# A change to a kernel

A Trainium2 kernel in Tile. Each change is traced through the code before it is run; then its result is given, and at the end why.

## The inputs

From the reference program:

~~~python
D_MODEL = 1024
BATCH = 1
SEQ = 1024
DEPTH = 1
CHUNK = 64
Q_BLOCK = 128
PLE_DIM = 256
ROPE_THETA = 10000.0
DA_HEADS = 4
DA_QK_DIM = 64
DA_V_DIM = 128
DA_QK_W = DA_HEADS * 2 * DA_QK_DIM
DA_V_W = DA_HEADS * DA_V_DIM
ML_HEADS = 4
ML_DIM = 128
ML_W = ML_HEADS * ML_DIM
ML_CONV = 4
D_FF = 2816
FF_CONV = 3
EPS = 1e-6
IN_SIZES = (DA_QK_W, DA_QK_W, DA_V_W, 2 * ML_W, ML_W, ML_W, 2 * ML_HEADS, D_MODEL, D_MODEL)
N_IN = DA_QK_W * 2 + DA_V_W + 2 * ML_W + ML_W + ML_W + 2 * ML_HEADS + 2 * D_MODEL
kernel_name = "diffattn_mlstm_gated_hybrid_block"
_first_inputs = setup_inputs
_narrow_inputs = setup_inputs
~~~

The reference program's inputs, by name, type and shape:

~~~text
x: float32 [1, 1024, 1024]
p: float32 [1, 1, 1024, 256]
norm1_g: float32 [1, 1024]
w_in: float32 [1, 1024, 5640]
b_if: float32 [1, 8]
conv_m_w: float32 [1, 4, 1024]
lam_q1: float32 [1, 64]
lam_k1: float32 [1, 64]
lam_q2: float32 [1, 64]
lam_k2: float32 [1, 64]
da_norm_g: float32 [1, 128]
ml_norm_g: float32 [1, 128]
w_ya: float32 [1, 512, 1024]
w_yb: float32 [1, 512, 1024]
w_o: float32 [1, 1024, 1024]
norm2_g: float32 [1, 1024]
w_up: float32 [1, 1024, 5632]
conv_f_w: float32 [1, 3, 2816]
conv_f_b: float32 [1, 2816]
w_down: float32 [1, 2816, 1024]
w_ple: float32 [1, 256, 1024]
w_pg: float32 [1, 1024, 1024]
final_g: float32 [1024]
~~~

## The kernel

This version passes the check below. Parts that the changes do not touch are left out, as marked.

~~~python
import math
from contextlib import ExitStack
import numpy as np
import concourse.bass as bass
import concourse.tile as tile
from concourse import mybir
from concourse._compat import with_exitstack
F32 = mybir.dt.float32
F32R = mybir.dt.float32r
AF = mybir.ActivationFunctionType
ALU = mybir.AluOpType
AX = mybir.AxisListType
PSUM = bass.MemoryType.PSUM
DRAM = bass.MemoryType.DRAM
P = 128
D = 1024
S = 1024
HALF = 512
KD = D // P
NTB = S // P
H = 4
CHUNK = 64
PLE = 256
D_FF = 2816
NFF = D_FF // P
PLE_TOK = 384
FF_GROUPS = (2, 2, 2, 2, 2, 1)
PLE_EARLY = 4
OUT_ORDER = (0, 4, 1, 5, 2, 6, 3, 7)
EPS = 1e-6
LAM_INIT = 0.8 - 0.6 * math.exp(-0.3 * 0)
NEG = -3.0e38
MASKED = -1.0e30
T_Q, T_K, T_VA, T_QM, T_KM, T_VM, T_OM, T_GA, T_GB = 0, 4, 8, 12, 16, 20, 24, 28, 36
_VEC_COLS = {}
# ... lines 36 to 43 left out
N_VEC = _vec_n
@with_exitstack
def block_kernel(ctx: ExitStack, tc: tile.TileContext, a: dict, out: bass.AP):
    nc = tc.nc
    PE, ACT, DVE, POOL, SP = nc.tensor, nc.scalar, nc.vector, nc.gpsimd, nc.sync
    cst = ctx.enter_context(tc.tile_pool(name="cst", bufs=1))
    wp = ctx.enter_context(tc.tile_pool(name="wp", bufs=3))
    xp = ctx.enter_context(tc.tile_pool(name="xp", bufs=16))
    ps_ctx = ExitStack()
    pools = {}
    def psum_phase(tag, **bufs):
        ps_ctx.close()
        pools.clear()
        for kind, n in bufs.items():
            pools[kind] = ps_ctx.enter_context(tc.tile_pool(name=f"ps_{kind}_{tag}", bufs=n, space=PSUM))
    psum_phase("a", acc=2, mid=2, big=2)
    drp = ctx.enter_context(tc.tile_pool(name="drp", bufs=1, space=DRAM))
    vec = cst.tile([P, N_VEC], F32, tag="vec", name="vec")
    SP.dma_start(out=vec, in_=a["vecs"])
    ident = cst.tile([P, P], F32, tag="ident", name="ident")
    SP.dma_start(out=ident, in_=a["ident"])
    ones = cst.tile([P, P], F32, tag="ones", name="ones")
    DVE.memset(ones, 1.0)
    mhalf = cst.tile([P, NTB], F32, tag="mhalf", name="mhalf")
    DVE.memset(mhalf, -0.5)
    def v(name, i=0, n=1):
        lo = _VEC_COLS[name][0] + i
        return vec[:, lo:lo + n]
    def acc(name):
        return pools["acc"].tile([P, HALF], F32, tag="acc", name=name)
    def mid(name):
        if "mid" not in pools:
            return acc(name)
        return pools["mid"].tile([P, HALF], F32, tag="mid", name=name)
    def big(name):
        return pools["big"].tile([P, S], F32, tag="big", name=name)
    def half_slice(half):
        return slice(half * HALF, (half + 1) * HALF)
    def split(hi, lo, src, scale=None, lo_eng=None):
        if scale is None:
            ACT.activation(out=hi, in_=src, func=AF.Copy)
            (lo_eng or DVE).tensor_tensor(out=lo, in0=src, in1=hi.bitcast(F32), op=ALU.subtract)
        else:
            ACT.activation(out=hi, in_=src, func=AF.Copy, scale=scale)
            DVE.scalar_tensor_tensor(
                out=lo, in0=src, scalar=scale, in1=hi.bitcast(F32), op0=ALU.mult, op1=ALU.subtract)
    def load_w(dram, nk, cols=P, lo_eng=None):
        pieces = []
        k0 = 0
        while k0 < nk:
            n = min(4, nk - k0)
            wf = wp.tile([P, 4, P], F32, tag="wf", name="wf")
            wh = wp.tile([P, 4, P], F32R, tag="wh", name="wh")
            wl = wp.tile([P, 4, P], F32R, tag="wl", name="wl")
# ... lines 98 to 103 left out
    def gemm_part(w, rhs, c, ps):
        n = len(w)
        for k in range(n):
            wh, wl = w[k]
            xh, xl = rhs[k]
            PE.matmul(ps, wh, xh[:, c], start=(k == 0), stop=False)
            PE.matmul(ps, wh, xl[:, c], start=False, stop=False)
            PE.matmul(ps, wl, xh[:, c], start=False, stop=(k == n - 1))
        return ps
    def gemm(w, rhs, name, evict, wide=False):
        pw = big(name) if wide else None
        for half in range(2):
            c = half_slice(half)
            evict(half, c, gemm_part(w, rhs, c, pw[:, c] if wide else acc(name)))
    def rms_cols(ss, dst, tbs, name):
        pcol = mid(f"pcol_{name}")
        n = len(tbs)
        for i, tb in enumerate(tbs):
            PE.matmul(pcol[:, i:i + 1], ss[:, i * P:(i + 1) * P], ones[:, 0:1], start=True, stop=True)
        ms = cst.tile([P, NTB], F32, tag="rms_ms", name="ms")
        DVE.tensor_scalar(out=ms[:, :n], in0=pcol[:, :n], scalar1=1.0 / D, scalar2=EPS, op0=ALU.mult, op1=ALU.add)
        POOL.tensor_tensor(out=dst[:, tbs[0]:tbs[0] + n], in0=ms[:, :n], in1=mhalf[:, :n], op=ALU.pow)
    def rms_bcast(cols, tbs, dst, name):
        for q in range(0, len(tbs), 4):
            pbc = mid(f"pbc_{name}")
            for i, tb in enumerate(tbs[q:q + 4]):
                dg = cst.tile([P, P], F32, tag="rms_dg", name="dg", bufs=2)
                DVE.tensor_scalar(out=dg, in0=ident, scalar1=cols[:, tb:tb + 1], scalar2=None, op0=ALU.mult)
                PE.matmul(pbc[:, i * P:(i + 1) * P], ones, dg, start=True, stop=True)
            n = len(tbs[q:q + 4])
            ACT.activation(out=dst[:, q * P:(q + n) * P], in_=pbc[:, :n * P], func=AF.Copy)
    def sumsq(ss, src, first, pool, n=S, eng=POOL):
        if first:
            ACT.activation(out=ss, in_=src, func=AF.Square)
        else:
            sq = pool.tile([P, n], F32, tag="sq", name="sq")
            ACT.activation(out=sq, in_=src, func=AF.Square)
            eng.tensor_tensor(out=ss, in0=ss, in1=sq, op=ALU.add)
    ALL_TB = list(range(NTB))
    rstd = cst.tile([P, S], F32, tag="rstd", name="rstd1")
    rcol = cst.tile([P, NTB], F32, tag="rcol", name="rcol")
    first = {t: load_w(a["w_in"][t], KD, lo_eng=DVE) for t in (T_Q, T_K)}
    xg = []
    with tc.tile_pool(name="ld", bufs=3) as ld:
        ss = ld.tile([P, S], F32, tag="ss", name="ss1", bufs=1)
        for k in range(KD):
            xt = ld.tile([P, S], F32, tag="xt", name="xt", bufs=6)
            SP.dma_start(out=xt, in_=a["xT"][k * P:(k + 1) * P, :])
            hi = xp.tile([P, S], F32R, tag="X", name="xh")
            lo = xp.tile([P, S], F32R, tag="X", name="xl")
            DVE.tensor_scalar(out=hi, in0=xt, scalar1=v("g1", k), scalar2=None, op0=ALU.mult)
            DVE.scalar_tensor_tensor(out=lo, in0=xt, scalar=v("g1", k), in1=hi.bitcast(F32),
                                     op0=ALU.mult, op1=ALU.subtract)
            sumsq(ss, xt, k == 0, ld, eng=DVE if k >= KD - 2 else POOL)
            xg.append((hi, lo))
# ... lines 159 to 165 left out
    def z_tile(t, name, evict):
        if t in ahead:
            for half, ps in enumerate(ahead.pop(t)):
                evict(half, half_slice(half), ps)
        else:
            gemm(load_w(a["w_in"][t], KD), xg, name, evict, wide=t == T_VA)
    def tok_tile(t, tmp, pool, tag, width, name, bufs):
        tk = pool.tile([P, NTB, width], F32, tag=tag, name=name, bufs=bufs)
        def evict(half, c, ps):
            fm = tmp()
            DVE.tensor_tensor(out=fm[:, c], in0=ps, in1=rstd[:, c], op=ALU.mult)
            pt = mid("pt")
            for i in range(4):
                PE.transpose(pt[:, i * P:(i + 1) * P], fm[:, (half * 4 + i) * P:(half * 4 + i + 1) * P], ident)
            ACT.activation(
                out=tk[:, half * 4:half * 4 + 4, 0:P],
                in_=pt.rearrange("p (a b) -> p a b", a=4), func=AF.Copy)
        z_tile(t, f"ps_{name}", evict)
        return tk
    mg = cst.tile([P, 3, 32], F32, tag="mg", name="mg")
    bc_d = drp.tile([2, 32, P], F32, tag="bc_d", name="bc_d")
    def mlstm_gates(at):
        small = at.tile([P, HALF], F32, tag="sw", name="gsmall", bufs=1)
        wgf = small[:, 0:64].rearrange("p (k g) -> p k g", k=KD)
        SP.dma_start(out=wgf, in_=a["w_g"])
        wg = at.tile([P, S], F32R, tag="qk", name="wg", bufs=NQK)
# ... lines 192 to 194 left out
        g16 = at.tile([16, S], F32, tag="raw", name="g16", bufs=2)
# ... lines 196 to 209 left out
        DVE.tensor_tensor(out=gl, in0=pgv[:, :, 0:8], in1=gl, op=ALU.add)
# ... lines 211 to 213 left out
        rows_t = at.tile([32, S], F32, tag="raw", name="rows", bufs=2)
# ... lines 215 to 220 left out
        DVE.tensor_scalar(out=ig, in0=pr[0:32, 0:P], scalar1=v("bi")[0:32], scalar2=None, op0=ALU.add)
        DVE.tensor_scalar(out=fx, in0=pr[0:32, P:2 * P], scalar1=v("bf")[0:32], scalar2=None, op0=ALU.add)
        y, z, z2, pz = rows[2:6]
        DVE.scalar_tensor_tensor(out=y, in0=fx, scalar=-1.0, in1=fx, op0=ALU.mult, op1=ALU.max)
        ACT.activation(out=y, in_=y, func=AF.Exp, scale=-1.0)
        DVE.tensor_scalar(out=z, in0=y, scalar1=2.0, scalar2=None, op0=ALU.add)
        DVE.reciprocal(out=z, in_=z)
        DVE.tensor_tensor(out=z, in0=z, in1=y, op=ALU.mult)
        DVE.tensor_tensor(out=z2, in0=z, in1=z, op=ALU.mult)
        DVE.tensor_scalar(out=pz, in0=z2, scalar1=1.0 / 15.0, scalar2=None, op0=ALU.mult)
        for d in (13, 11, 9, 7, 5, 3):
            DVE.scalar_tensor_tensor(out=pz, in0=pz, scalar=1.0 / d, in1=z2, op0=ALU.add, op1=ALU.mult)
        DVE.scalar_tensor_tensor(out=pz, in0=pz, scalar=1.0, in1=z, op0=ALU.add, op1=ALU.mult)
        DVE.tensor_scalar(out=fx, in0=fx, scalar1=0.0, scalar2=None, op0=ALU.min)
        DVE.scalar_tensor_tensor(out=fx, in0=pz, scalar=-2.0, in1=fx, op0=ALU.mult, op1=ALU.add)
        b, u, ml = rows[2], rows[0], rows[3]
        DVE.tensor_tensor_scan(out=b, data0=ones[0:32, :], data1=fx, initial=0.0, op0=ALU.mult, op1=ALU.add)
        DVE.tensor_tensor(out=u, in0=ig, in1=b, op=ALU.subtract)
        DVE.tensor_tensor_scan(out=ml, data0=u, data1=u, initial=NEG, op0=ALU.max, op1=ALU.max)
        pl = mid("pl")
# ... lines 241 to 243 left out
        DVE.tensor_copy(out=el, in_=pl[0:1, 0:64])
# ... lines 245 to 252 left out
        mpc = at.tile([32, 1], F32, tag="cc", name="mpc", bufs=3)
        DVE.tensor_copy(out=mpc, in_=pc[0:32, 0:1])
        nm_, bm, wi, em, wk = rows[4], rows[5], rows[1], rows[5], rows[2]
        DVE.tensor_scalar(out=nm_, in0=ml, scalar1=mpc, scalar2=-1.0, op0=ALU.max, op1=ALU.mult)
        DVE.tensor_tensor(out=bm, in0=b, in1=nm_, op=ALU.subtract)
        ACT.activation(out=wi, in_=nm_, func=AF.Exp, bias=mpc)
        ACT.activation(out=em, in_=bm, func=AF.Exp, scale=-1.0)
# ... lines 260 to 267 left out
    vmp = vmp_ctx.enter_context(tc.tile_pool(name="vmp", bufs=4, side="right"))
    aop_ctx = ExitStack()
    aop = aop_ctx.enter_context(tc.tile_pool(name="aop", bufs=5, side="right"))
    NQK = 9
    aos = []
    with tc.tile_pool(name="att", bufs=1) as at:
        sc_ = at.tile([P, 256], F32, tag="raw", name="lamv", bufs=2)
        SP.dma_start(out=sc_, in_=a["lam"].partition_broadcast(P))
        tab_c = at.tile([P, S], F32, tag="tabc", name="tab_c")
        tab_s = at.tile([P, S], F32, tag="tabs", name="tab_s")
        SP.dma_start(out=tab_c, in_=a["rope_c"])
        SP.dma_start(out=tab_s, in_=a["rope_s"])
        lp = at.tile([P, 2, 64], F32, tag="oh", name="lp", bufs=2)
        lr = at.tile([P, 2], F32, tag="lr", name="lr")
        lv = sc_.rearrange("p (m two d) -> p m two d", m=2, two=2)
        DVE.tensor_tensor(out=lp, in0=lv[:, :, 0, :], in1=lv[:, :, 1, :], op=ALU.mult)
        DVE.tensor_reduce(out=lr, in_=lp, axis=AX.X, op=ALU.add)
        ACT.activation(out=lr, in_=lr, func=AF.Exp)
        neglam = at.tile([P, 1], F32, tag="neglam", name="neglam")
        DVE.tensor_tensor(out=neglam, in0=lr[:, 1:2], in1=lr[:, 0:1], op=ALU.subtract)
        DVE.tensor_scalar(out=neglam, in0=neglam, scalar1=-LAM_INIT, scalar2=None, op0=ALU.add)
        def raw_tile(name="raw"):
            return at.tile([P, S], F32, tag="raw", name=name, bufs=2)
        UP, DN = slice(0, 64), slice(64, 128)
        def qk_tile(name):
            return at.tile([P, S], F32R, tag="qk", name=name, bufs=NQK)
        def rope_evict(scale, split_parts):
            raw = raw_tile()
            def evict(half, c, ps):
                sw = at.tile([P, HALF], F32, tag="sw", name="sw", bufs=1)
                r = raw[:, c]
                DVE.scalar_tensor_tensor(out=r, in0=ps, scalar=scale, in1=rstd[:, c], op0=ALU.mult, op1=ALU.mult)
                for g in range(4):
                    o = g ^ 1
                    SP.dma_start(out=sw[g * 32:(g + 1) * 32, :], in_=raw[o * 32:(o + 1) * 32, c])
                POOL.tensor_tensor(out=r, in0=r, in1=tab_c[:, c], op=ALU.mult)
                DVE.tensor_tensor(out=sw, in0=sw, in1=tab_s[:, c], op=ALU.mult)
                DVE.tensor_tensor(out=r, in0=r, in1=sw, op=ALU.add)
                split_parts(raw, c)
            return evict
        def sub(out, in0, in1, eng=DVE):
            eng.tensor_tensor(out=out, in0=in0, in1=in1.bitcast(F32), op=ALU.subtract)
        def make_q(h):
            q0, q1 = qk_tile("q0"), qk_tile("q1")
            def parts(rt, c):
                ACT.activation(out=q0[UP, c], in_=rt[UP, c], func=AF.Copy)
                ACT.activation(out=q1[DN, c], in_=rt[DN, c], func=AF.Copy)
                sub(q0[DN, c], rt[UP, c], q0[UP, c])
                sub(q1[UP, c], rt[DN, c], q1[DN, c])
            z_tile(T_Q + h, "ps_q", rope_evict(0.125, parts))
            return q0, q1
        def make_k(h):
            k0, k1, kl = qk_tile("k0"), qk_tile("k1"), qk_tile("kl")
            def parts(rt, c):
                ACT.activation(out=k0[UP, c], in_=rt[UP, c], func=AF.Copy)
                ACT.activation(out=k1[DN, c], in_=rt[DN, c], func=AF.Copy)
                DVE.tensor_copy(out=k0[DN, c], in_=k0[UP, c].bitcast(F32))
                DVE.tensor_copy(out=k1[UP, c], in_=k1[DN, c].bitcast(F32))
                sub(kl[UP, c], rt[UP, c], k0[UP, c], POOL)
                sub(kl[DN, c], rt[DN, c], k1[DN, c])
            z_tile(T_K + h, "ps_k", rope_evict(1.0, parts))
            return (k0, k1), kl
        def make_va(h):
            return tok_tile(T_VA + h, raw_tile, aop, "va", P, "va", 5)
        def norm_tail(aoh, oh, s2, half):
            DVE.tensor_scalar(out=s2, in0=s2, scalar1=1.0 / P, scalar2=EPS, op0=ALU.mult, op1=ALU.add)
            POOL.tensor_tensor(out=s2, in0=s2, in1=mhalf[:, 0:4], op=ALU.pow)
            DVE.tensor_scalar(out=s2, in0=s2, scalar1=1.0 - LAM_INIT, scalar2=None, op0=ALU.mult)
            POOL.tensor_tensor(out=oh, in0=oh, in1=s2.unsqueeze(2).to_broadcast([P, 4, P]), op=ALU.mult)
            po = mid("po")
            for i in range(4):
                PE.transpose(po[:, i * P:(i + 1) * P], oh[:, i, :], ident)
            ACT.activation(out=aoh[:, half_slice(half)], in_=po, func=AF.Copy, scale=v("gda"))
        tails = []
        def attend(h, qs, ks, kl, va):
            aoh = aop.tile([P, S], F32, tag="va", name="aoh")
            for qb in range(NTB):
                nk = (qb + 1) * P
                qc = slice(qb * P, (qb + 1) * P)
                rs = at.tile([P, 2], F32, tag="rsum", name="rsum", bufs=3)
                nm = at.tile([P, 2], F32, tag="nmax", name="nmax", bufs=3)
                def scores(o, m, n0, n1):
                    r = (UP, DN)[m]
                    PE.matmul(o, qs[m][:, qc], ks[m][:, n0:n1], start=True, stop=False)
                    PE.matmul(o, qs[m][r, qc], kl[r, n0:n1], start=False, stop=True)
                def expo(m, e, s_):
                    ACT.activation(out=e, in_=s_, func=AF.Exp, bias=nm[:, m:m + 1], scale=1.0,
                                   accum_out=rs[:, m:m + 1])
                if nk <= HALF:
# ... lines 357 to 361 left out
                    et = at.tile([P, S], F32, tag="e", name="e", bufs=4)
# ... lines 363 to 365 left out
                else:
                    es = []
                    for m in range(2):
# ... lines 369 to 374 left out
                        et = at.tile([P, S], F32, tag="e", name="e", bufs=4)
                        expo(m, et[:, :nk], ps[:, :nk])
                        es.append(et[:, :nk])
                rr = at.tile([P, 2], F32, tag="rr", name="rr", bufs=3)
                DVE.reciprocal(out=rr, in_=rs)
                cc = at.tile([P, 1], F32, tag="cc", name="cc", bufs=3)
# ... lines 381 to 383 left out
                wT = at.tile([P, S], F32, tag="wT", name="wT", bufs=2)
# ... lines 385 to 394 left out
                if i == 0:
                    oh = at.tile([P, 4, P], F32, tag="oh", name="oh", bufs=2)
                    s2 = at.tile([P, 4], F32, tag="s2", name="s2", bufs=2)
# ... lines 398 to 420 left out
    yp = yp_ctx.enter_context(tc.tile_pool(name="yp", bufs=16))
    ao_hl = []
    for h in range(H):
        hi = yp.tile([P, S], F32R, tag="y", name="aoh")
        lo = yp.tile([P, S], F32R, tag="y", name="aol")
# ... lines 426 to 430 left out
    with tc.tile_pool(name="mw", bufs=4) as mw:
        mask = mw.tile([P, P], F32, tag="mask", name="mask", bufs=1)
        SP.dma_start(out=mask, in_=a["mask"])
        def work(name, w=S):
            return mw.tile([P, w], F32, tag="m", name=name)
        def half_tile(name):
            return mw.tile([P, HALF], F32, tag="sg", name=name, bufs=2)
        def conv_silu(t, name, scale):
            cv = mw.tile([P, S], F32, tag="cv", name="cv", bufs=3)
            i = t - T_QM
            prev = []
            def evict(half, c, ps):
                zr = mw.tile([P, 3 + HALF], F32, tag="zr", name="zr", bufs=2)
# ... lines 444 to 461 left out
        def gate_sigmoid(t, name, then, tile_of):
            def evict(half, c, ps):
                g = tile_of(c)
                DVE.tensor_tensor(out=g, in0=ps, in1=rstd[:, c], op=ALU.mult)
                ACT.activation(out=g, in_=g, func=AF.Sigmoid)
                then(half, c, g)
            z_tile(t, f"ps_{name}", evict)
        def mlstm_head(h):
# ... lines 470 to 474 left out
            dec = mw.tile([P, NTB], F32, tag="dec", name="dec", bufs=2)
# ... lines 476 to 495 left out
            C = None
            for c in range(NTB):
# ... lines 498 to 503 left out
                if c < NTB - 1:
                    pc = mid("pc")
                    PE.matmul(pc[:, :P + 1], kw[:, cs], v1[:, c, :], start=True, stop=True)
                    Cn = mw.tile([P, P + 1], F32, tag="C", name="C", bufs=2)
# ... lines 508 to 512 left out
                    C = Cn
            def col(name):
                return mw.tile([P, NTB], F32, tag=name, name=name, bufs=2)
# ... lines 516 to 532 left out
        def mlstm_out(h, num):
            om = vmp.tile([P, NTB, P + 1], F32, tag="vm", name="om").rearrange("p a b -> p (a b)")
            hi = yp.tile([P, S], F32R, tag="y", name="hmh")
            lo = yp.tile([P, S], F32R, tag="y", name="hml")
            def finish(half, c, om):
                pt = mid("pt")
                for i in range(4):
                    PE.transpose(pt[:, i * P:(i + 1) * P], num[:, half * 4 + i, 0:P], ident)
                DVE.scalar_tensor_tensor(out=om, in0=pt, scalar=v("gml"), in1=om, op0=ALU.mult, op1=ALU.mult)
                split(hi[:, c], lo[:, c], om)
            gate_sigmoid(T_OM + h, "om", finish, lambda c: om[:, c])
            hm_hl.append((hi, lo))
        def y_a(j):
            t = yp.tile([P, S], F32, tag="y", name="ya")
            gemm(load_w(a["w_ya"][j], 4), ao_hl, "ps_ya",
                 lambda half, c, ps: ACT.activation(out=t[:, c], in_=ps, func=AF.Copy))
            ya.append(t)
        def make_qk(h):
            return conv_silu(T_QM + h, "qm", None), conv_silu(T_KM + h, "km", P ** -0.5)
# ... lines 552 to 566 left out
    with tc.tile_pool(name="cp", bufs=8) as cp:
        sgb = []
        for j in range(KD):
            t = cp.tile([P, S], F32, tag="sgb", name="sgb")
# ... lines 571 to 573 left out
        for j in range(KD):
            hi = xp.tile([P, S], F32R, tag="X", name="mh")
            lo = xp.tile([P, S], F32R, tag="X", name="ml")
            def evict(half, c, ps):
                DVE.tensor_tensor(out=sgb[j][:, c], in0=ps, in1=sgb[j][:, c], op=ALU.mult)
                DVE.tensor_tensor(out=ya[j][:, c], in0=sgb[j][:, c], in1=ya[j][:, c], op=ALU.add)
                split(hi[:, c], lo[:, c], ya[j][:, c])
# ... lines 581 to 583 left out
    xr = ctx.enter_context(tc.tile_pool(name="xr", bufs=8))
    hp = ctx.enter_context(tc.tile_pool(name="hp", bufs=12))
    wr_ctx = ExitStack()
    wr = wr_ctx.enter_context(tc.tile_pool(name="wr", bufs=3))
    H0, H1 = half_slice(0), half_slice(1)
    def tt(eng, out, in0, in1, op):
        eng.tensor_tensor(out=out, in0=in0, in1=in1, op=op)
    def combo(pool, tag, name):
        t = pool.tile([P, S], F32R, tag=tag, name=name)
        return t[:, H0], t[:, H1]
    x1 = [None] * KD
    BLOCKS = ("B11", "T1", "T2", "B21", "T3", "B22", "T4")
    hb = {n: [None] * (KD // 2) for n in BLOCKS}
    st_ctx = ExitStack()
    st = st_ctx.enter_context(tc.tile_pool(name="st", bufs=3, side="right"))
    ff_ctx = ExitStack()
    ff = ff_ctx.enter_context(tc.tile_pool(name="ff", bufs=2, side="right"))
    ss2 = ff.tile([P, S], F32, tag="ac", name="ss2")
    def load_p(pool, tag, bufs=None):
        ph = []
        for k in range(PLE // P):
            hi = pool.tile([P, S], F32R, tag=tag, name="ph", bufs=bufs)
            lo = pool.tile([P, S], F32R, tag=tag, name="pl", bufs=bufs)
            for half in range(2):
                c = half_slice(half)
                t = wp.tile([P, HALF], F32, tag="wf", name="pf")
                SP.dma_start(out=t, in_=a["pT"][k * P:(k + 1) * P, c])
                split(hi[:, c], lo[:, c], t)
            ph.append((hi, lo))
        return ph
    ph = load_p(hp, "h")
    for n, j in enumerate(OUT_ORDER):
        t = xr.tile([P, S], F32, tag="x1", name="x1")
        SP.dma_start(out=t, in_=a["xT"][j * P:(j + 1) * P, :])
        x1[j] = t
        def evict(half, c, ps):
            tt(DVE, t[:, c], ps, t[:, c], ALU.add)
            if n == 0:
                ACT.activation(out=ss2[:, c], in_=t[:, c], func=AF.Square)
            else:
                sq = ff.tile([P, 2 + HALF], F32, tag="ar", name="sq")[:, 2:]
                ACT.activation(out=sq, in_=t[:, c], func=AF.Square)
                tt(DVE if n == KD - 1 else POOL, ss2[:, c], ss2[:, c], sq, ALU.add)
        gemm(load_w(a["w_o"][j], KD), merged, "ps_o", evict)
    rms_cols(ss2, rcol, ALL_TB, "n2")
    rms_bcast(rcol, ALL_TB, rstd, "n2")
    pd = [drp.tile([P, S], F32, tag=f"pd{j}", name=f"pd{j}") for j in range(PLE_EARLY)]
    def ple_early(j):
        t = ff.tile([P, S], F32, tag="ac", name="pp")
        gemm(load_w(a["w_ple"][j], PLE // P), ph, "ps_p",
             lambda half, c, ps: ACT.activation(out=t[:, c], in_=ps, func=AF.Copy))
        SP.dma_start(out=pd[j], in_=t)
    h2 = []
    for i in range(KD):
        h2.append(xp.tile([P, S], F32, tag="X", name="h2"))
    def normed(i, c):
        DVE.scalar_tensor_tensor(out=h2[i][:, c], in0=x1[i][:, c], scalar=v("g2", i), in1=rstd[:, c],
                                 op0=ALU.mult, op1=ALU.mult)
        return h2[i][:, c]
    def put_h(name, i, src, pool, tag, lo_eng):
        hb[name][i] = combo(pool, tag, name)
        split(*hb[name][i], src, lo_eng=lo_eng)
    def blocks_1():
        for i in range(4):
            put_h("B11", i, normed(i, H0), hp, "h", (DVE, POOL)[i % 2])
    def blocks_2():
        for i in range(4):
            normed(i, H1)
            tt(DVE, h2[i][:, H0], h2[i][:, H1], h2[i][:, H0], ALU.subtract)
            put_h("T1", i, h2[i][:, H0], hp, "h", POOL)
    def blocks_3():
        for i in range(4):
            normed(i + 4, H1)
            tt(DVE, h2[i][:, H0], h2[i + 4][:, H1], h2[i][:, H0], ALU.subtract)
            put_h("T2", i, h2[i][:, H0], hp, "h", POOL)
    def blocks_4():
        for i in range(4):
            put_h("B21", i, normed(i + 4, H0), xp, "X", (DVE, POOL)[i % 2])
        for i in range(4):
            tt(DVE, h2[i][:, H1], h2[i + 4][:, H1], h2[i][:, H1], ALU.subtract)
            put_h("T3", i, h2[i][:, H1], xp, "X", (DVE, POOL)[i % 2])
    def blocks_5():
        t4 = []
        for i in range(4):
            t4.append(st.tile([P, HALF], F32, tag="st", name="t4"))
            tt(POOL, t4[i], h2[i + 4][:, H0], h2[i][:, H0], ALU.subtract)
            put_h("B22", i, h2[i + 4][:, H1], xp, "X", DVE)
            if i == 1:
                for q in range(2):
                    put_h("T4", q, t4[q], xp, "X", DVE)
        for q in range(2, 4):
            put_h("T4", q, t4[q], xp, "X", DVE)
    def w_split(src, lo_eng, pool=None):
        n = src.shape[1]
        wh = (pool or wp).tile([P, 4, P], F32R, tag="wh", name="wh")[:, :n]
        wl = (pool or wp).tile([P, 4, P], F32R, tag="wl", name="wl")[:, :n]
        split(wh, wl, src, lo_eng=lo_eng)
        return [(wh[:, k], wl[:, k]) for k in range(n)]
    def prod(ps, w, rhs, more=False):
        n = len(w)
        for k in range(n):
            (wh, wl), (xh, xl) = w[k], rhs[k]
            kw = dict(skip_group_check=True) if more else {}
            PE.matmul(ps, wh, xh, start=(k == 0 and not more), stop=False, **kw)
            PE.matmul(ps, wh, xl, start=False, stop=False, **kw)
            PE.matmul(ps, wl, xh, start=False, stop=(k == n - 1), **kw)
    def copy(out, ps):
        ACT.activation(out=out, in_=ps, func=AF.Copy)
    def ws(n, name):
        return wp.tile([P, 4, P], F32, tag="wf", name=name)[:, :n]
    gd = [drp.tile([P, S], F32, tag=f"gd{t}", name=f"gd{t}") for t in range(NFF)]
    def up_weights():
        for t in range(NFF):
            ra = wr.tile([P, KD, P], F32, tag="wr", name="ra")
            SP.dma_start(out=ra, in_=a["w_up"][t])
            rg = wr.tile([P, KD, P], F32, tag="wr", name="rg")
            SP.dma_start(out=rg, in_=a["w_up"][NFF + t])
            A11, A12, A21, A22 = ra[:, 0:4], ra[:, 4:8], rg[:, 0:4], rg[:, 4:8]
            yield w_split(A11, POOL)
            S1, S2 = ws(4, "S1"), ws(4, "S2")
            tt(DVE, S1, A21, A22, ALU.add)
            yield w_split(S1, POOL)
            tt(DVE, S2, S1, A11, ALU.subtract)
            yield w_split(S2, DVE)
            yield w_split(A12, POOL)
            S3 = ws(4, "S3")
            tt(DVE, S3, A11, A21, ALU.subtract)
            yield w_split(S3, DVE)
            S4 = ws(4, "S4")
            tt(DVE, S4, A12, S2, ALU.subtract)
            yield w_split(S4, POOL)
            yield w_split(A22, DVE)
    w_stream, w_queue = up_weights(), []
    def next_w():
        while len(w_queue) < 3:
            w_queue.append(next(w_stream, None))
        return w_queue.pop(0)
    def up_pair(t, ff, rest, hooks):
        b2, b3, b4 = acc("b2"), acc("b3"), acc("b4")
        def half_of(tag, bufs=2):
            return ff.tile([P, HALF], F32, tag=tag, name=tag, bufs=bufs)
        ac = ff.tile([P, S], F32, tag="ac", name="ac")
        ar0 = ff.tile([P, 2 + HALF], F32, tag="ar", name="ar0")
        ar1 = ff.tile([P, 2 + HALF], F32, tag="ar", name="ar1")
        def conv(half, ar):
            o = ac[:, half_slice(half)]
            DVE.tensor_scalar(out=o, in0=ar[:, 2:], scalar1=v("cf", t * 3 + 2), scalar2=v("cb", t),
                              op0=ALU.mult, op1=ALU.add)
            for j in (1, 0):
                d = 0 if half else 2 - j
                DVE.scalar_tensor_tensor(out=o[:, d:], in0=ar[:, j + d:j + HALF], scalar=v("cf", t * 3 + j),
                                         in1=o[:, d:], op0=ALU.mult, op1=ALU.add)
            ACT.activation(out=o, in_=o, func=AF.Gelu_apprx_tanh)
        def hook():
            if hooks:
                hooks.pop(0)()
        s1, u2, s5 = half_of("s1", 1), half_of("u2", 1), half_of("s5")
        hook()
        prod(b2, next_w(), hb["B11"])
        copy(s1, b2)
        hook()
        prod(b3, next_w(), hb["T1"])
        copy(s5, b3)
        hook()
        prod(b2, next_w(), hb["T2"], more=True)
        copy(u2, b2)
        while rest:
            rest.pop()()
        hook()
        prod(b4, next_w(), hb["B21"])
        tt(DVE, ar0[:, 2:], b4, s1, ALU.add)
        hook()
        prod(b2, next_w(), hb["T3"], more=True)
        tt(DVE, s5, b2, s5, ALU.add)
        prod(b3, next_w(), hb["B22"], more=True)
        tt(DVE, ar1[:, 2:], b3, u2, ALU.add)
        conv(0, ar0)
        prod(b2, next_w(), hb["T4"], more=True)
        def finish():
            DVE.tensor_copy(out=ar1[:, 0:2], in_=ar0[:, HALF:HALF + 2])
            conv(1, ar1)
            tt(DVE, ac[:, H0], b2, ac[:, H0], ALU.mult)
            tt(DVE, ac[:, H1], ac[:, H1], s5, ALU.mult)
            SP.dma_start(out=gd[t], in_=ac)
        rest.append(finish)
    rest, hooks = [], [blocks_1, blocks_2, blocks_3, blocks_4, blocks_5]
    for t in range(NFF):
        if t == 0:
            hooks.pop(0)()
            hooks.pop(0)()
            hooks.insert(0, lambda: None)
            hooks.insert(0, lambda: None)
            for j in range(PLE_EARLY):
                ple_early(j)
        up_pair(t, ff, rest, hooks)
    rest.pop()()
    ff_ctx.close()
    f0s = [2 * sum(FF_GROUPS[:i]) for i in range(len(FF_GROUPS))]
    gblocks = {}
    def build(gi, k, pool):
        n, f0 = FF_GROUPS[gi], f0s[gi]
        slots = [(hp, "h")] * 12 + [(xp, "X")] * 2 if gi % 2 == 0 else [(xp, "X")] * 14
        gb = gblocks.setdefault(gi, {m: [None] * n for m in BLOCKS})
        def load(q, half):
            t = pool.tile([P, HALF], F32, tag="st", name="st")
            SP.dma_start(out=t, in_=gd[f0 + k + n * q][:, half_slice(half)])
            return t
        def put(m, src, lo_eng):
            gb[m][k] = combo(*slots[k * 7 + sum(gb[q][k] is not None for q in BLOCKS)], m)
            split(*gb[m][k], src, lo_eng=lo_eng)
        c1, c2 = load(0, 0), load(0, 1)
        put("B11", c1, POOL)
        tt(DVE, c1, c2, c1, ALU.subtract)
        put("T1", c1, DVE)
        c4 = load(1, 1)
        tt(DVE, c1, c4, c1, ALU.subtract)
        put("T2", c1, POOL)
        tt(DVE, c2, c4, c2, ALU.subtract)
        put("T3", c2, POOL)
        put("B22", c4, POOL)
        c3 = load(1, 0)
        put("B21", c3, POOL)
        tt(DVE, c1, c3, c1, ALU.subtract)
        put("T4", c1, DVE)
    dw = {}
    def down_weights():
        for gi, (n, f0) in enumerate(zip(FF_GROUPS, f0s)):
            for q in range(2):
                raw = []
                for j, pool in ((2 * q, wp), (2 * q + 1, wd)):
                    ra = wr.tile([P, KD, P], F32, tag="wr", name="ra")[:, :4 * n]
                    SP.dma_start(out=ra[:, :2 * n], in_=a["w_down"][j][:, f0:f0 + 2 * n, :])
                    SP.dma_start(out=ra[:, 2 * n:], in_=a["w_down"][j + KD // 2][:, f0:f0 + 2 * n, :])
                    raw.append((j, pool, ra, *(ra[:, i * n:(i + 1) * n] for i in range(4))))
                    w = w_split(ra[:, :2 * n], POOL, pool)
                    dw[gi, j, "A11"], dw[gi, j, "A12"] = w[:n], w[n:]
                yield
                sums = []
                for j, pool, ra, A11, A12, A21, A22 in raw:
                    S21 = ws(2 * n, "S21")
                    tt(DVE, S21[:, n:], A21, A22, ALU.add)
                    tt(DVE, S21[:, :n], S21[:, n:], A11, ALU.subtract)
                    w = w_split(S21, POOL, pool)
                    dw[gi, j, "S2"], dw[gi, j, "S1"] = w[:n], w[n:]
                    sums.append(S21)
                yield
                for (j, pool, ra, A11, A12, A21, A22), S21 in zip(raw, sums):
                    S34 = ws(2 * n, "S34")
                    tt(DVE, S34[:, :n], A11, A21, ALU.subtract)
                    tt(DVE, S34[:, n:], A12, S21[:, :n], ALU.subtract)
                    w = w_split(S34, POOL, pool)
                    dw[gi, j, "S3"], dw[gi, j, "S4"] = w[:n], w[n:]
                yield
                for j, pool, ra, A11, A12, A21, A22 in raw:
                    dw[gi, j, "A22"] = w_split(A22, POOL, pool)
                yield
    def down_pair(gi, j):
        gb = gblocks[gi]
        j1, j2 = j, j + KD // 2
        xa, xb, xc, xd = x1[j1][:, H0], x1[j1][:, H1], x1[j2][:, H0], x1[j2][:, H1]
        b2, b3, b4 = acc("b2"), acc("b3"), acc("b4")
        for ps, w, blk, more, x in (
                (b2, "A11", "B11", False, xa), (b3, "S1", "T1", False, xd), (b2, "S2", "T2", True, xb),
                (b4, "A12", "B21", False, xa), (b2, "S3", "T3", True, xd), (b3, "S4", "B22", True, xb),
                (b2, "A22", "T4", True, xc)):
            prod(ps, dw[gi, j, w], gb[blk], more)
            tt(DVE, x, ps, x, ALU.add)
            yield
    with tc.tile_pool(name="st2", bufs=4) as st2, tc.tile_pool(name="wd", bufs=3) as wd:
        def build_part(gi, part):
            if gi < len(FF_GROUPS) and part < FF_GROUPS[gi]:
                build(gi, part, st if gi == 0 or part else st2)
        ws_ = down_weights()
        next(ws_), next(ws_)
        build_part(0, 0)
        build_part(0, 1)
        for gi in range(len(FF_GROUPS)):
            for q in range(2):
                build_part(gi + 1, q)
                next(ws_)
                for step, _ in enumerate(zip(down_pair(gi, 2 * q), down_pair(gi, 2 * q + 1))):
                    if step in (2, 4, 5):
                        next(ws_, None)
    st_ctx.close()
    wr_ctx.close()
    with tc.tile_pool(name="fin", bufs=2) as fp:
        ph = load_p(fp, "ph", 4)
        def load_wpg(j):
            hi = xp.tile([P, KD, P], F32R, tag="X", name="wpgh")
            lo = xp.tile([P, KD, P], F32R, tag="X", name="wpgl")
            for k in range(0, KD, 4):
                wf = wp.tile([P, 4, P], F32, tag="wf", name="wf")
                SP.dma_start(out=wf, in_=a["w_pg"][j][:, k:k + 4, :])
                split(hi[:, k:k + 4, :], lo[:, k:k + 4, :], wf)
            return [(hi[:, k, :], lo[:, k, :]) for k in range(KD)]
        wpg = []
        x2 = []
        for j in range(KD):
            hi, lo = ((hp if 2 * j + i < 12 else fp).tile(
                [P, S], F32R, tag="h", name=("x2h", "x2l")[i], bufs=12 if 2 * j + i < 12 else 4) for i in range(2))
            for half in range(2):
                c = half_slice(half)
                split(hi[:, c], lo[:, c], x1[j][:, c])
            x2.append((hi, lo))
        def final_norm(ss, t0, t1):
            n = t1 - t0
            tbs = list(range(t0 // P, t1 // P))
            rms_cols(ss, rcol, tbs, "n3")
            rb = fp.tile([P, PLE_TOK], F32, tag="sg", name="rb")
            rms_bcast(rcol, tbs, rb, "n3")
            for j in range(KD):
                o = x1[j][:, t0:t1]
                DVE.scalar_tensor_tensor(out=o, in0=o, scalar=v("gf", j), in1=rb[:, :n], op0=ALU.mult, op1=ALU.mult)
                SP.dma_start(out=out[j * P:(j + 1) * P, t0:t1], in_=o)
        pending = None
        for t0, t1 in ((0, 384), (384, 768), (768, 1024)):
            n = t1 - t0
            c = slice(t0, t1)
            ss = fp.tile([P, PLE_TOK], F32, tag="ss", name="ss3")
            for j in range(KD):
                if t0 == 0:
                    wpg.append(load_wpg(j))
                pg = gemm_part(wpg[j], x2, c, acc("ps_pg")[:, :n])
                sg = fp.tile([P, PLE_TOK], F32, tag="sg", name="sgp")[:, :n]
                ACT.activation(out=sg, in_=pg, func=AF.Sigmoid)
                if j < PLE_EARLY:
                    pp = wp.tile([P, HALF], F32, tag="wf", name="pp")[:, :n]
                    SP.dma_start(out=pp, in_=pd[j][:, c])
                else:
                    pp = gemm_part(load_w(a["w_ple"][j], PLE // P, lo_eng=DVE), ph, c, acc("ps_p")[:, :n])
                DVE.tensor_tensor(out=sg, in0=pp, in1=sg, op=ALU.mult)
                DVE.tensor_tensor(out=x1[j][:, c], in0=x1[j][:, c], in1=sg, op=ALU.add)
                if j == 0:
                    ACT.activation(out=ss[:, :n], in_=x1[j][:, c], func=AF.Square)
                else:
                    ACT.activation(out=sg, in_=x1[j][:, c], func=AF.Square)
                    DVE.tensor_tensor(out=ss[:, :n], in0=ss[:, :n], in1=sg, op=ALU.add)
                if j == 3 and pending:
                    final_norm(*pending)
            pending = (ss, t0, t1)
        final_norm(*pending)
    ps_ctx.close()
def _tiles(w, order=None):
    k, n = w.shape
    return np.ascontiguousarray(w.reshape(k // P, P, n // P, P).transpose(2, 1, 0, 3))
def _cols(vv):
    return np.ascontiguousarray(vv.reshape(-1, P).T)
def _layout(inp):
    f = {k: np.asarray(x) for k, x in inp.items()}
    w_in = f["w_in"][0]
    e = -np.arange(0, 64, 2, dtype=np.float32) / np.float32(64)
    inv = (10000.0 ** e.astype(np.float64)).astype(np.float32)
    ang = (np.arange(S, dtype=np.float32)[:, None] * inv[None, :]).astype(np.float64)
    cos, sin = np.cos(ang).astype(np.float32).T, np.sin(ang).astype(np.float32).T
    w_main = np.concatenate([w_in[:, :3584], w_in[:, 3592:]], axis=1)
    vecs = np.zeros((P, N_VEC), np.float32)
    def put(name, arr):
        lo, hi = _VEC_COLS[name]
        vecs[:arr.shape[0], lo:hi] = arr
    put("g1", _cols(f["norm1_g"][0]))
    put("g2", _cols(f["norm2_g"][0]))
    put("gf", _cols(f["final_g"]))
    put("cm", f["conv_m_w"][0].reshape(4, 8, P).transpose(2, 1, 0).reshape(P, 32))
    put("cf", f["conv_f_w"][0].reshape(3, NFF, P).transpose(2, 1, 0).reshape(P, NFF * 3))
    put("cb", _cols(f["conv_f_b"][0]))
    put("gda", f["da_norm_g"][0].reshape(P, 1))
    put("gml", f["ml_norm_g"][0].reshape(P, 1))
    put("bi", np.repeat(f["b_if"][0, :4], 8).reshape(32, 1))
    put("bf", np.repeat(f["b_if"][0, 4:], 8).reshape(32, 1))
    s_ = np.arange(P)
    return {
        "vecs": vecs,
        "ident": np.eye(P, dtype=np.float32),
        "mask": np.where(s_[:, None] <= s_[None, :], 0.0, MASKED).astype(np.float32),
        "rope_c": np.ascontiguousarray(np.tile(cos, (4, 1))),
        "rope_s": np.ascontiguousarray(np.tile(np.concatenate([-sin, sin], 0), (2, 1))),
        "lam": np.concatenate([f[n][0] for n in ("lam_q1", "lam_k1", "lam_q2", "lam_k2")]),
        "xT": np.ascontiguousarray(f["x"][0].T),
        "pT": np.ascontiguousarray(f["p"][0, 0].T),
        "w_in": _tiles(w_main),
        "w_g": np.ascontiguousarray(w_in[:, 3584:3592].reshape(KD, P, 8).transpose(1, 0, 2)),
        "w_ya": _tiles(f["w_ya"][0]),
        "w_yb": _tiles(f["w_yb"][0]),
        "w_o": _tiles(f["w_o"][0]),
        "w_up": _tiles(f["w_up"][0]),
        "w_down": _tiles(f["w_down"][0]),
        "w_ple": _tiles(f["w_ple"][0]),
        "w_pg": _tiles(f["w_pg"][0]),
    }
def kernel(**inputs):
    import concourse.bacc as _bacc
    from concourse.bass_utils import run_bass_kernel_spmd as _run
    nc = _bacc.Bacc("TRN2", target_bir_lowering=False, num_devices=1)
    arrays = _layout(inputs)
    aps = {
        k: nc.dram_tensor(k, x.shape, mybir.dt.from_np(x.dtype), kind="ExternalInput").ap()
        for k, x in arrays.items()
    }
    out = nc.dram_tensor("out_0_dram", (D, S), F32, kind="ExternalOutput").ap()
    with tile.TileContext(nc) as tc:
        block_kernel(tc, aps, out)
    r = _run(nc, [arrays], core_ids=[0])
    return np.ascontiguousarray(r.results[0]["out_0_dram"].T)[None]
~~~

## The check

Each version is built for the chip and then run in the instruction-level simulator with its race detector on. The run must end, and the outputs must be finite and agree with the reference within bounds. A version can fail by a data race, a semaphore race, a deadlock, NaN or inf, wrong values, a read of memory that it has not written, or a refusal by the build. The simulator fills memory that was never written with NaN and refuses most reads of bytes that still belong to an earlier tile. Tile gives a tile its slot at its first write; tiles of one tag take their slots in the order in which the code first writes them, while other ready work may be reordered; a deadlock over slots is found when the kernel is built.

## Change 1, to the kernel above

~~~diff
--- before.py
+++ after.py
@@ -793,18 +793,18 @@
             split(*gb[m][k], src, lo_eng=lo_eng)
         c1, c2 = load(0, 0), load(0, 1)
         put("B11", c1, POOL)
-        tt(DVE, c1, c2, c1, ALU.subtract)
-        put("T1", c1, DVE)
+        tt(POOL, c1, c2, c1, ALU.subtract)
+        put("T1", c1, POOL)
         c4 = load(1, 1)
-        tt(DVE, c1, c4, c1, ALU.subtract)
+        tt(POOL, c1, c4, c1, ALU.subtract)
         put("T2", c1, POOL)
-        tt(DVE, c2, c4, c2, ALU.subtract)
+        c3 = load(1, 0)
+        put("B21", c3, POOL)
+        tt(POOL, c2, c4, c2, ALU.subtract)
         put("T3", c2, POOL)
         put("B22", c4, POOL)
-        c3 = load(1, 0)
-        put("B21", c3, POOL)
-        tt(DVE, c1, c3, c1, ALU.subtract)
-        put("T4", c1, DVE)
+        tt(POOL, c1, c3, c1, ALU.subtract)
+        put("T4", c1, POOL)
     dw = {}
     def down_weights():
         for gi, (n, f0) in enumerate(zip(FF_GROUPS, f0s)):
@@ -815,7 +815,7 @@
                     SP.dma_start(out=ra[:, :2 * n], in_=a["w_down"][j][:, f0:f0 + 2 * n, :])
                     SP.dma_start(out=ra[:, 2 * n:], in_=a["w_down"][j + KD // 2][:, f0:f0 + 2 * n, :])
                     raw.append((j, pool, ra, *(ra[:, i * n:(i + 1) * n] for i in range(4))))
-                    w = w_split(ra[:, :2 * n], POOL, pool)
+                    w = w_split(ra[:, :2 * n], DVE, pool)
                     dw[gi, j, "A11"], dw[gi, j, "A12"] = w[:n], w[n:]
                 yield
                 sums = []
@@ -823,7 +823,7 @@
                     S21 = ws(2 * n, "S21")
                     tt(DVE, S21[:, n:], A21, A22, ALU.add)
                     tt(DVE, S21[:, :n], S21[:, n:], A11, ALU.subtract)
-                    w = w_split(S21, POOL, pool)
+                    w = w_split(S21, DVE, pool)
                     dw[gi, j, "S2"], dw[gi, j, "S1"] = w[:n], w[n:]
                     sums.append(S21)
                 yield
@@ -831,11 +831,11 @@
                     S34 = ws(2 * n, "S34")
                     tt(DVE, S34[:, :n], A11, A21, ALU.subtract)
                     tt(DVE, S34[:, n:], A12, S21[:, :n], ALU.subtract)
-                    w = w_split(S34, POOL, pool)
+                    w = w_split(S34, DVE, pool)
                     dw[gi, j, "S3"], dw[gi, j, "S4"] = w[:n], w[n:]
                 yield
                 for j, pool, ra, A11, A12, A21, A22 in raw:
-                    dw[gi, j, "A22"] = w_split(A22, POOL, pool)
+                    dw[gi, j, "A22"] = w_split(A22, DVE, pool)
                 yield
     def down_pair(gi, j):
         gb = gblocks[gi]
~~~

### Trace

1. The diff, hunk by hunk.
 - Hunk 1, in `build`: the four `tt` subtractions on `c1` and `c2` move from DVE to POOL. The lo parts of `T1` and `T4` move from DVE to POOL. `c3 = load(1, 0)` and `put("B21", c3, POOL)` move from after `put("B22", ...)` to before `tt(POOL, c2, c4, c2, ...)`. Touched: tag `st` of `st` (bufs=3) or `st2` (bufs=4), tags `h` and `X`, and the index into `slots`.
 - Hunk 2, in `down_weights`: `w_split(ra[:, :2 * n], DVE, pool)`, the lo part of A11/A12; tags `wh`, `wl` of `wp` or `wd`.
 - Hunk 3: the lo part of S21 goes to DVE, same tags.
 - Hunk 4: the lo parts of S34 and of A22 go to DVE, same tags.

2. Engine legality of the moved subtractions. `tt` calls `eng.tensor_tensor(out, in0, in1, op)`. `c1`, `c2`, `c4` are `[P, HALF]` F32 tiles from `pool.tile(..., tag="st")`, in SBUF. The Trainium skill's page on PSUM forbids GpSimd only PSUM operands, and none is here. The printed code already runs this form on POOL over the same pool: `tt(POOL, t4[i], h2[i + 4][:, H0], h2[i][:, H0], ALU.subtract)`. The operands are legal.

3. Engine legality of `split` with `lo_eng=DVE`. The line is `(lo_eng or DVE).tensor_tensor(out=lo, in0=src, in1=hi.bitcast(F32), op=ALU.subtract)`. `src` is a slice of `ra`, `S21` or `S34`, all SBUF F32, and `lo` is F32R. `yield w_split(S2, DVE)` already has the same shape and types. Inputs start at partition 0, so the quadrant warning does not apply. This closes.

4. Values of the moved arithmetic. Originally c1 runs: B11=c1; c1=c2-c1 (T1); c1=c4-c1 (T2); c1=c3-c1 (T4). c2 becomes c4-c2 (T3). B22=c4, B21=c3. After the change, `put("B21", c3, POOL)` reads c3 only, and `tt(POOL, c2, c4, c2, ...)` reads c2 and c4, neither altered by the B21 lines. All seven blocks keep their values. In-place updates of c1 after each `put` are write-after-read pairs on a tile, which Tile orders by semaphores.

5. The index into `slots`. `slots[k * 7 + sum(gb[q][k] is not None for q in BLOCKS)]` counts the blocks already set. New order: B11 0, T1 1, T2 2, B21 3, T3 4, B22 5, T4 6. For gi=0, k=0 all seven indices 0..6 lie in `[(hp, "h")] * 12`. For k=1, B21 is 10 and T3 is 11, both `h`; B22 is 12 and T4 is 13, both `X`. The totals stay at 12 `h` and 2 `X`. For odd gi all 14 are `X`. No index leaves the list, and every `gb[m][k]` is set once.

6. Which pool feeds `build`. `build(gi, part, st if gi == 0 or part else st2)`. So `build_part(0, 0)` and `build_part(0, 1)` use `st`, opened by `tc.tile_pool(name="st", bufs=3, side="right")`. Its tag `st` has three slots. Later part 1 of each two-wide group uses `st` too, and part 0 uses `st2` with four slots.

7. Slots of `st` before `build_part(0, 0)`. `blocks_5` makes four t4 tiles. Each is last read by its `put_h("T4", q, t4[q], xp, "X", DVE)`, so all four are released once those splits are done; this does not involve `build`. At best, three slots are free.

8. By hand, the old order with three slots, k=0:
 - c1 takes slot 0, c2 slot 1, c4 slot 2.
 - `put("T3", c2, POOL)` is the last read of c2, so slot 1 frees.
 - `put("B22", c4, POOL)` is the last read of c4, so slot 2 frees.
 - c3 is loaded into slot 1 or 2 while c1 still holds slot 0 for T4.
 At most three tiles are live. That is why bufs=3 sufficed.

9. By hand, the new order with three slots, k=0:
 - c1 slot 0, c2 slot 1, c4 slot 2, after `c4 = load(1, 1)`.
 - Then `c3 = load(1, 0)` issues `SP.dma_start(out=t, ...)`, the first write of a fourth tile of tag `st`.
 - c1 is still read by `tt(POOL, c1, c3, c1, ...)` and by the T4 split. That also needs c3 itself, so slot 0 cannot free first.
 - c2 is still read by `tt(POOL, c2, c4, c2, ...)` and by the T3 split.
 - c4 is still read by that same `tt` and by the B22 split.
 So c3 must wait for c2 or c4 to be released.

10. Could reordering rescue it? The `tt` on c2 is ready without c3, and other ready work may be reordered. But c2's release also needs `put("T3", c2, POOL)`, whose first line writes `hi` in a new `combo` tile of pool `hp`, tag `h`, index 4. The code writes the B21 `combo` tile, index 3 of the same tag `h`, earlier. Tiles of one tag are first written in code order, so T3's tile cannot be first written before B21's. B21's first write is `ACT.activation(out=hi, in_=src, func=AF.Copy)` with `src` = c3. That needs c3's load.

11. Is c4 a way out? Its last read is the B22 split, index 5, again tag `h` for k=0. It stands after B21 and T3 in the same tag, so it is behind the same write. The cycle is: c3's DMA waits for a slot; the slot waits for the T3 or B22 split; those wait for B21's first write; B21 waits for c3. Free slots of `h` do not matter, since only the order within the tag binds.

12. The remaining cases. For gi=0, k=1, B22 goes to tag `X` at index 12, so c4 might be released without B21 there, but k=0 comes first. Part 1 of odd groups uses `st` with all blocks in `X`, which repeats the k=0 cycle. Part 0 for gi≥1 uses `st2` with four slots, so c1, c2, c4, c3 fit.

13. The weight hunks again. `w_split` takes the same `wh` and `wl` tiles in the same order, so only the engine of the subtraction moves. `ra`, `S21` and `S34` are released after the same reads. These hunks add no wait to the cycle.

14. Weighing. The arithmetic, engine choices and indices hold. The moved `c3 = load(1, 0)` raises the live `st` tiles in `build(0, 0, st)` from three to four against bufs=3, and every release of c1, c2 or c4 lies behind B21 in tag `h`. That holds on any schedule that keeps the tag order. The forecast is that the scheduler finds no slot for c3 and reports a deadlock at the build, before any value is computed.

Verdict before the run: it deadlocks (chance of passing: 4 in 100).

### Result

The version deadlocked.

~~~text
DeadlockException: Deadlock detected!
Tile st_10487 (needed by I-10488, InstDMACopy from kernel.py::789) is waiting for a slot of tag 'st' (without tag= or offset=, a tile's tag is its name) of pool 'st' (bufs=3); all of that tag's slots are held by st_10470, st_10472, st_10481.
Tile ra_10674 (needed by I-10675, InstDMACopy from kernel.py::815) is waiting for a slot of tag 'wr' of pool 'wr' (bufs=3); all of that tag's slots are held by ra_10442, ra_10449, ra_10667.
Tile wh_10631 (needed by I-10633, InstActivation from kernel.py::84) is waiting for a slot of tag 'wh' (without tag= or offset=, a tile's tag is its name) of pool 'wp' (bufs=3); all of that tag's slots are held by wh_10445, wh_10459, wh_10572.
Tile wh_10635 (needed by I-10637, InstActivation from kernel.py::84) is waiting for a slot of tag 'wh' (without tag= or offset=, a tile's tag is its name) of pool 'wd' (bufs=3); all of that tag's slots are held by wh_10452, wh_10466, wh_10579.
Tile st_10910 (needed by I-10911, InstDMACopy from kernel.py::789) is waiting for a slot of tag 'st' (without tag= or offset=, a tile's tag is its name) of pool 'st2' (bufs=4); all of that tag's slots are held by st_10536, st_10538, st_10547, st_10553.
If the tiles on a line above must be live at the same time, raise bufs= for their tag or give some of them another tag.
  line 983, in kernel: with tile.TileContext(nc) as tc:
~~~

## Trying a fix

Steps 9 to 11 found it: st_10487 is c3, and st_10470, st_10472, st_10481 are c1, c2, c4, filling bufs=3 of pool 'st'. Release c2 by the T3 split before c3's B21; that keeps B21 ahead of B22 and every engine move, and adds no slot.

~~~diff
--- before.py
+++ after.py
@@ -799,8 +799,8 @@
         tt(POOL, c1, c4, c1, ALU.subtract)
         put("T2", c1, POOL)
+        tt(POOL, c2, c4, c2, ALU.subtract)
+        put("T3", c2, POOL)
         c3 = load(1, 0)
         put("B21", c3, POOL)
-        tt(POOL, c2, c4, c2, ALU.subtract)
-        put("T3", c2, POOL)
         put("B22", c4, POOL)
         tt(POOL, c1, c3, c1, ALU.subtract)
~~~

With T3 at index 3 and B21 at index 4, c2's release needs nothing of c3, so c3 takes c2's slot and three tiles are live at most. For k=1 of group 0, B21 takes index 11 in tag h and B22 index 12 in X, leaving the totals at 12 and 2. A fault hidden in the engine moves is the remaining risk, a small one, since their operands are all SBUF tiles. Chance of passing: 94 in 100.

The patched version passed the check.

The run confirms that three slots carry `build` with T3 ahead of B21, though the patched version was not run on a chip. The patch cures the fault for the check and keeps every engine move. It gives up the load of c3 ahead of the T3 subtraction; `bufs=4` on `st` is another place to mend, untried and at a cost in SBUF.

## Why change 1 failed

Two rules decide the case: a tag has only `bufs` slots, which the message shows, and tiles of one tag are first written in code order, which is stated with the check. Before the change, T3 and B22 stood ahead of the load of c3, so the releases of c2 and c4 needed nothing that came from c3.

On a chip. The build stops while the instructions are being ordered, so no program exists and nothing reaches a chip.

The trace in hindsight. The forecast was right. Steps 9 to 11 decided it and hold: step 9 counted the live `st` tiles against the slots, and steps 10 and 11 closed the two ways out through the order of first writes in tag `h`.

The patched version keeps the Pool subtractions and the DVE splits, so it bears out steps 2, 3 and 13. It also shows that B21 may stay ahead of B22, since the release of c2 alone is enough. What step 12 says of part 1 of the odd groups under the failing order was not run, because the build stopped at an earlier call. No step rested on left-out lines.

To carry over. When a load is moved earlier among in-place updates on a small pool, count the live tiles of its tag against `bufs` at the new place. Then check whether some holder can be released without the new load: a holder cannot if a remaining reader needs the load itself, or must first write a tile of some tag behind one that needs it.
